# A change to a kernel

A Trainium2 kernel in raw Bass. Each change is traced through the code before it is run; then its result is given, and at the end why.

## The inputs

From the reference program:

~~~python
D_MODEL = 1024
BATCH = 1
SEQ = 1024
DEPTH = 1
MEM_LEN = 256
HEAD_DIM = 64
SWA_HEADS = 8
SWA_KV_HEADS = 2
WINDOW = 128
BLOCK = 128
N_BUCKETS = 32
MAX_DISTANCE = 128
GLA_HEADS = 4
GLA_DK = 32
GLA_DV = 64
GLA_RANK = 16
GLA_TAU = 16.0
GLA_CHUNK = 32
MEM_HEADS = 4
D_FF = 2816
EPS = 1e-6
SWA_Q_W = SWA_HEADS * HEAD_DIM
SWA_KV_W = SWA_KV_HEADS * HEAD_DIM
GLA_QK_W = GLA_HEADS * GLA_DK
GLA_V_W = GLA_HEADS * GLA_DV
MEM_Q_W = MEM_HEADS * HEAD_DIM
MIX_W = SWA_Q_W + GLA_V_W + MEM_Q_W
IN_SIZES = (SWA_Q_W, SWA_KV_W, SWA_KV_W, GLA_QK_W, GLA_QK_W, GLA_V_W, GLA_V_W, GLA_RANK, MEM_Q_W)
IN_W = SWA_Q_W + 2 * SWA_KV_W + 2 * GLA_QK_W + 2 * GLA_V_W + GLA_RANK + MEM_Q_W
kernel_name = "hymba_swa_sink_gla_memxattn_macaron"
_drawn_inputs = setup_inputs
def setup_inputs(seed: int = 0) -> dict:
    key = jax.random.key(seed)
    ks = jax.random.split(key, 24)
    L, D = DEPTH, D_MODEL
    return {
        "x": _normal(ks[0], (BATCH, SEQ, D), 1.0),
        "mem": _normal(ks[1], (BATCH, MEM_LEN, D), 1.0),
        "ffn1_norm": _gain(ks[2], (L, D)),
        "ffn1_w_gate": _normal(ks[3], (L, D, D_FF), D ** -0.5),
        "ffn1_w_up": _normal(ks[4], (L, D, D_FF), D ** -0.5),
        "ffn1_w_down": _normal(ks[5], (L, D_FF, D), D_FF ** -0.5),
        "mix_norm": _gain(ks[6], (L, D)),
        "mem_norm": _gain(ks[7], (L, D)),
        "w_in": _normal(ks[8], (L, D, IN_W), D ** -0.5),
        "w_mem_kv": _normal(ks[9], (L, D, 2 * MEM_Q_W), D ** -0.5),
        "swa_q_norm": _gain(ks[10], (L, HEAD_DIM)),
        "swa_k_norm": _gain(ks[11], (L, HEAD_DIM)),
        "swa_sinks": _normal(ks[12], (L, SWA_HEADS), 0.5),
        "rel_bias": _normal(ks[13], (N_BUCKETS, SWA_HEADS), 0.2),
        "gla_w_gate_up": _normal(ks[14], (L, GLA_RANK, GLA_QK_W), GLA_RANK ** -0.5),
        "gla_b_gate": _normal(ks[15], (L, GLA_QK_W), 0.01),
        "gla_out_norm": _gain(ks[16], (L, GLA_DV)),
        "mem_q_norm": _gain(ks[17], (L, HEAD_DIM)),
        "mem_k_norm": _gain(ks[18], (L, HEAD_DIM)),
        "w_out": _normal(ks[19], (L, MIX_W, D), MIX_W ** -0.5),
        "ffn2_norm": _gain(ks[20], (L, D)),
        "ffn2_w_gate": _normal(ks[21], (L, D, D_FF), D ** -0.5),
        "ffn2_w_up": _normal(ks[22], (L, D, D_FF), D ** -0.5),
        "ffn2_w_down": _normal(ks[23], (L, D_FF, D), D_FF ** -0.5),
    }
def setup_inputs(seed=0):
    import zlib
    import numpy as np
    out = dict(_drawn_inputs(seed))
    spreads = {}
    factors = {'mem_norm': 8.0,
     'swa_q_norm': 8.0,
     'swa_k_norm': 8.0,
     'swa_sinks': 64.0,
     'rel_bias': 13.095,
     'gla_b_gate': 43.909,
     'gla_out_norm': 11.306,
     'mem_q_norm': 8.0,
     'mem_k_norm': 8.0,
     'ffn2_norm': 3.103}
    for name, (base, spread) in spreads.items():
        noise = np.random.default_rng([zlib.crc32(name.encode()), seed]).standard_normal(out[name].shape)
        drawn = base * np.exp(spread * noise) if base else spread * noise
        out[name] = __import__('jax').numpy.asarray(drawn.astype(out[name].dtype))
    for name, factor in factors.items():
        out[name] = (out[name] * factor).astype(out[name].dtype)
    return out
~~~

## The kernel

This version passes the check below. Parts that the changes do not touch are left out, as marked.

~~~python
from contextlib import ExitStack
import itertools
import numpy as np
import concourse.bass as bass
from concourse import mybir
F32 = mybir.dt.float32
F32R = mybir.dt.float32r
U8 = mybir.dt.uint8
ALU = mybir.AluOpType
ACT = mybir.ActivationFunctionType
AX = mybir.AxisListType
P = 128
D = 1024
T = 1024
KT = D // P
HALF = 512
# ... lines 17 to 20 left out
KB = 1024
# ... lines 22 to 24 left out
HEAD = 64
SWA_HEADS = 8
# ... lines 27 to 30 left out
GLA_DK, GLA_DV, GLA_RANK, GLA_TAU = 32, 64, 16, 16.0
LEVELS = 8
SPLITS = LEVELS - 1
# ... lines 34 to 45 left out
def split_product(nc, out, w_hi, w_lo, x_hi, x_lo, first, last, resumed=False):
    nc.tensor.matmul(out, w_hi, x_hi, start=first, stop=False, skip_group_check=resumed)
    nc.tensor.matmul(out, w_hi, x_lo, start=False, stop=False, skip_group_check=resumed)
    return nc.tensor.matmul(out, w_lo, x_hi, start=False, stop=last, skip_group_check=resumed)
def build(nc, x_in, mem_in, w_gate1, w_up1, w_down1, w_proj, w_mem, w_out, w_gate2, w_up2, w_down2, gains_in,
# ... lines 51 to 53 left out
    with ctx:
        sb = lambda name, shape, dt=F32: ctx.enter_context(nc.sbuf_tensor(name, shape, dt))
        sem = lambda name: ctx.enter_context(nc.semaphore(name))
# ... lines 57 to 66 left out
        sinks = sb("sinks", [P, SWA_HEADS])
# ... lines 68 to 71 left out
        masks = sb("masks", [P, SPLITS, HEAD], U8)
        rstd_tok = sb("rstd_tok", [P, KT + 2])
        places = itertools.count()
        def place(at, *tensors):
            skip = [(f"skip{next(places)}", [P, at // 4], F32)] if at else []
            return phase(*skip, *tensors)[len(skip):]
        xT, hT_hi, hT_lo = place(0, ("xT", [P, KT, T], F32), ("hT_hi", [P, KT, T], F32R), ("hT_lo", [P, KT, T], F32R))
        qg, kg = zip(*[place((48 + 32 * i) * KB, (f"qg{i}", [P, SPLITS, P], F32), (f"kg{i}", [P, SPLITS, P], F32))
# ... lines 80 to 85 stand in the diff
        act_dram = nc.dram_tensor("act_dram", (len(PARTS) * PAIRS * P, HALF), F32, kind="Internal").ap()
        x_dram = nc.dram_tensor("x_dram", (D, T), F32, kind="Internal").ap()
        his, los, raws = {}, {}, {}
        for c, r in enumerate(PARTS):
            his[r], los[r] = place((32 + 16 * c) * KB, (f"hi{r}", [P, KK, HALF], F32R), (f"lo{r}", [P, KK, HALF], F32R))
            raws[r] = place((40 + 16 * c) * KB, (f"raw{r}", [P, KK, HALF], F32))[0]
        los["B22"] = place(24 * KB, ("loB22_head", [P, KK, HALF], F32R))[0]
        his["B12"], los["B12"] = his["T4"], his["T3"]
        ring8 = place(196 * KB, ("ring8", [P, 2, HALF], F32R))[0]
        ring, w_raw = place(144 * KB, ("ring", [P, RING, 2, HALF], F32R), ("w_raw", [P, 2, 4, HALF], F32))
# ... lines 96 to 112 left out
        qT, mqT = place(96 * KB, ("qT", [P, 4, T], F32), ("mqT", [P, 2, T], F32))
        kT, mkT, mv, vg, gqk, log_a, ggT = place(
            144 * KB, ("kT", [P, T], F32), ("mkT", [P, 2, MEM], F32), ("mv", [P, 2, 2 * P], F32),
            ("vg", [P, NB, 3 * P], F32), ("gqk", [P, 2, T], F32), ("log_a", [P, NB, P], F32), ("ggT", [P, 2, T], F32))
        p_hi, p_lo = place(120 * KB, ("p_hi", [P, 3, D], F32R), ("p_lo", [P, 3, D], F32R))
# ... lines 118 to 127 left out
        A_T = (A_T0, A_T1)
        bias, Pg0 = place(184 * KB, ("bias", [P, SWA_HEADS, 2 * P], F32), ("Pg0", [P, 4, 2 * P], F32))
        P_of = [Pg0[:], Pg1[:], rstd[:].rearrange("p (h k) -> p h k", h=4)]
        PT = (glu, PT1, glu)
        ps = ctx.enter_context(nc.psum_tensor("ps", [P, 8, HALF], F32))
        BANK_X, BANK_Y, BANK_BIAS, BANK_NORM = (0, 2), (1, 3), 4, 6
        DOWN_X, DOWN_Y = 4, 0
# ... lines 135 to 138 left out
        mem_landed, bias_stored, bias_landed = sem("mem_landed"), sem("bias_stored"), sem("bias_landed")
# ... lines 140 to 152 left out
        scored, probs_ready, inverted, scaled, turned, pt_ready, values_done, shifted, sums_ready = [sem(n) for n in (
            "scored probs_ready inverted scaled turned pt_ready values_done shifted sums_ready").split()]
        (biased, swa_hi_ready, swa_lo_ready, mem_y_hi_ready, mem_y_lo_ready, spans_landed, span_summed, decay_ready, q_gated,
         k_gated, edge_ready, diag_set, level_ready, level_taken, k_hat_turned, k_hat_copied, kv_ready, state_ready,
         state_spread, o_ready, o_copied) = [sem(n) for n in (
# ... lines 158 to 191 left out
        def upper(t, l):
            s = P >> (l + 1)
            return t.rearrange("p (a u c) -> p a u c", u=2, c=s)[:, :, 1, :]
# ... lines 195 to 197 left out
        def wait(eng, s, value):
            if isinstance(value, int) and value <= 0:
                return
            eng.wait_ge(s, value)
# ... lines 202 to 235 left out
        def x_in_place(dve, f, h, m):
            if f == 0:
                dve.wait_ge(x_landed[4 * h + m // 2], 16)
            else:
                dve.wait_ge(out_added, out_count(2 * m + h))
                dve.wait_ge(proj_ready, NG + 2 * KT)
# ... lines 242 to 315 left out
        def head_tensor(pe, f):
            b = Base(f)
            for part_i, r in enumerate(HEAD_PARTS[:4]):
                h = int(r[2]) - 1
                for u in range(4 * (int(r[1]) - 1), 4 * int(r[1])):
# ... lines 321 to 323 left out
                    for k in range(KK):
                        if first:
                            pe.wait_ge(part_ready, part_count(f, r, k))
                        kc = slice(k * P, (k + 1) * P)
# ... lines 328 to 424 left out
        def ffn_tensor(pe, f):
            b = Base(f)
            def body(i, first, last):
                n = b.pair + i
                for pos, (name, r) in enumerate(PRODUCTS):
                    for x in range(2):
# ... lines 431 to 448 left out
                        bank = (BANK_X if name in ("P1", "P6", "P7", "P4") else BANK_Y)[x]
                        for k in range(KK):
                            if first and x == 0:
                                pe.wait_ge(part_ready, part_count(f, r, k))
                            kc = slice(k * P, (k + 1) * P)
# ... lines 454 to 477 left out
        def ffn_scalar(act, f):
# ... lines 479 to 512 left out
            def op(i, s, last):
                to = ahead(i, s, last)
# ... lines 515 to 561 left out
        def ffn_vector(dve, f):
# ... lines 563 to 593 left out
            def op(i, s, last):
                to = ahead(i, s, last)
# ... lines 596 to 723 left out
        EVICTS = {"P1": (0, 0, 0, DOWN_X), "P2": (4, 0, 0, DOWN_Y), "P6": (8, 0, 1, DOWN_X), "P7": (12, 1, 1, DOWN_X),
# ... lines 725 to 742 left out
        def down_tensor(pe, f):
            b = Base(f)
            for p, (name, r) in enumerate(DOWN_PRODUCTS):
                bank = DOWN_X if name in ("P1", "P6", "P7", "P4") else DOWN_Y
# ... lines 747 to 777 left out
        def down_vector(dve, f):
# ... lines 779 to 781 left out
            for q in range(DOWN_STEPS):
# ... lines 783 to 788 left out
                if q % PAIRS == PAIRS - 1 and name != "P5":
                    n, mh, h, bank = EVICTS[name]
# ... lines 791 to 865 left out
        def spans_pool(pool):
# ... lines 867 to 869 left out
            for l in range(2, LEVELS):
                pool.wait_ge(span_built, l - 1)
                nc.gpsimd.tensor_tensor(at, at, masks_f[:, l, :], ALU.add).then_inc(span_built, 1)
            pool.wait_ge(span_built, SPLITS)
            for l in range(SPLITS):
                c = P >> (l + 1)
                mid = lower(at, l)[:, :, c - 1:c].to_broadcast([P, HEAD // c, c])
                nc.gpsimd.tensor_tensor(upper(spans_raw[:, l, :], l), upper(at, l), mid, ALU.subtract).then_inc(span_built, 1)
                nc.gpsimd.tensor_tensor(lower(spans_raw[:, l, :], l), mid, lower(at, l), ALU.subtract).then_inc(span_built, 1)
            pool.wait_ge(span_built, 3 * SPLITS)
# ... lines 880 to 901 left out
        def norm_root(act, n, halves=range(NHALF)):
            for h in halves:
                bank = ps[:, BANK_NORM + h, :]
                act.wait_ge(norm_summed, NHALF * n + h + 1)
                nc.scalar.activation(bank, bank, ACT.Sqrt, bias=eps[:, 0:1], scale=1.0 / D).then_inc(norm_rooted, 1)
# ... lines 907 to 914 left out
        def norm_hi(act, n, m, h):
# ... lines 916 to 918 left out
            nc.scalar.activation(part(hT_hi, m, h), part(xT, m, h), ACT.Copy,
                                 scale=gains[:, n, m:m + 1]).then_inc(h_hi_ready, 1)
# ... lines 921 to 934 left out
        def norm_vector(dve, n, m, h):
            dve.wait_ge(h_hi_ready, split_count(n, m, h))
            dve.wait_ge(op_ready, Base(0).down_op + 2 * 6 * PAIRS)
            nc.vector.scalar_tensor_tensor(out=part(hT_lo, m, h), in0=part(xT, m, h), scalar=gains[:, n, m:m + 1],
                                           in1=part(hT_hi, m, h).bitcast(F32), op0=ALU.mult,
                                           op1=ALU.subtract).then_inc(h_ready, 1)
        def norm_pool(pool, n):
            started = set()
            for m, h in square_steps(n):
# ... lines 944 to 950 left out
                if h not in started:
                    started.add(h)
                    nc.gpsimd.tensor_scalar(acc, glu[:, c % 2, :], 1.0, 1.0, ALU.mult, ALU.mult).then_inc(sumsq_added, 1)
                elif n == 1 or m < KT - 1:
                    pool.wait_ge(sumsq_added, c - 1)
                    nc.gpsimd.tensor_tensor(acc, acc, glu[:, c % 2, :], ALU.add).then_inc(sumsq_added, 1)
# ... lines 957 to 970 left out
        def unit_scalar(act, u):
            s = u % 3
            act.wait_ge(p_landed[s], 16 * (u // 3 + 1))
            if u < 3:
                act.wait_ge(masks_ready, SPLITS)
                act.wait_ge(spans_stored, 16)
            if u == NPROJ:
                act.wait_ge(span_summed, NB)
            if u == NPROJ + 1:
                act.wait_ge(values_done, unit_count(1, NB - 1))
            if u == NPROJ + 2:
                act.wait_ge(turned, unit_count(1, NB - 1))
            wait(act, proj_ready, unit_free(u))
            nc.scalar.activation(p_hi[:, s, :], p_raw[:, s, :], ACT.Copy).then_inc(p_hi_ready, 1)
        def unit_vector(dve, u, engine=None):
# ... lines 986 to 989 left out
            if NPROJ < u < NPROJ + 3:
                dve.wait_ge(o_ready, NB)
            (engine or nc.vector).tensor_tensor(p_lo[:, s, :], p_raw[:, s, :], p_hi[:, s, :].bitcast(F32),
                                    ALU.subtract).then_inc(p_ready, 1)
# ... lines 994 to 1004 left out
        NG = len(groups)
# ... lines 1006 to 1016 left out
        normed = [("mk0", 0), ("mk1", 0)] + [(n, h) for n in ("k", "q0", "q1", "q2", "q3", "mq0", "mq1")
# ... lines 1018 to 1035 left out
        def head_square(act, i, src, w):
            wait(act, head_summed, i - 1)
            nc.scalar.activation(head_buffer(i, w), src, ACT.Square).then_inc(head_squared, 1)
        def head_sum(pe, i, w):
            pe.wait_ge(head_squared, i + 1)
            wait(pe, head_normed, i - 1)
            nc.tensor.matmul(head_bank(i, w), head_ones[:, :], head_buffer(i, w), start=True,
                             stop=True).then_inc(head_summed, 1)
        def head_root(act, i, w):
            act.wait_ge(head_summed, i + 1)
            nc.scalar.activation(head_bank(i, w), head_bank(i, w), ACT.Sqrt, bias=eps[:, 0:1],
                                 scale=1.0 / HEAD).then_inc(head_rooted, 1)
        def head_norm(dve, i, at, gain, w):
            dve.wait_ge(head_rooted, i + 1)
            bank = head_bank(i, w)
            nc.vector.reciprocal(bank, bank).then_inc(head_inverted, 1)
            dve.wait_ge(head_inverted, i + 1)
# ... lines 1053 to 1058 stand in the diff
            n, h = groups[i - DELAY]
            if n == "glr":
                return ("gate", h)
            if (n, h) in normed:
                return ("norm", normed.index((n, h)))
            return None
        def proj_tensor(pe):
            for i, (n, h) in enumerate(groups):
                us = units_of(n)
                for u in us:
                    pe.wait_ge(p_ready, u + 1)
# ... lines 1070 to 1075 stand in the diff
                    kc = slice(k * P, (k + 1) * P)
                    if n == "v":
                        pe.wait_ge(h_ready, split_count(1, k, h // 4))
                        tok = slice(h * P, (h + 1) * P)
                        mm = split_product(nc, ps[:, i % 4, 0:3 * P], hT_hi[:, k, tok], hT_lo[:, k, tok],
                                           p_hi[:, 0:3, kc], p_lo[:, 0:3, kc], k == 0, k == KT - 1)
                    elif n == "mv":
                        tok = slice(h * P, (h + 1) * P)
                        mm = split_product(nc, ps[:, i % 4, 0:2 * P], memT_hi[:, k, tok], memT_lo[:, k, tok],
                                           p_hi[:, 0:2, kc], p_lo[:, 0:2, kc], k == 0, k == KT - 1)
                    elif n in ("mk0", "mk1"):
                        s = us[0] % 3
                        mm = split_product(nc, ps[:, i % 4, 0:MEM], p_hi[:, s, kc], p_lo[:, s, kc],
                                           memT_hi[:, k, :], memT_lo[:, k, :], k == 0, k == KT - 1)
# ... lines 1090 to 1096 stand in the diff
                    pe.wait_ge(sumsq_added, sumsq_count(1))
                    pe.wait_ge(down_added, Base(1).evict)
                    for t in range(NB):
                        mm = nc.tensor.matmul(ps[:, 5, t:t + 1], rstd[:, t * P:(t + 1) * P], ones[:, 0:1],
# ... lines 1101 to 1115 left out
                if small and small[0] == "gate":
                    g = small[1]
                    pe.wait_ge(proj_taken, gi[("glr", g)] + 1)
# ... lines 1119 to 1123 left out
                elif small:
                    j = small[1]
                    if j < 2:
                        pe.wait_ge(gate_summed, 2)
# ... lines 1128 to 1135 left out
        def mem_split_scalar(act):
            act.wait_ge(mem_landed, 16)
            for k in range(KT):
                nc.scalar.activation(memT_hi[:, k, :], memT[:, k, :], ACT.Copy,
                                     scale=mem_gain[:, k:k + 1]).then_inc(mem_hi_ready, 1)
        def mem_split_vector(dve):
            for k in range(KT):
                dve.wait_ge(mem_hi_ready, k + 1)
                nc.vector.scalar_tensor_tensor(out=memT_lo[:, k, :], in0=memT[:, k, :], scalar=mem_gain[:, k:k + 1],
                                               in1=memT_hi[:, k, :].bitcast(F32), op0=ALU.mult,
                                               op1=ALU.subtract).then_inc(mem_lo_ready, 1)
        def proj_scalar(act):
            mem_split_scalar(act)
            act.wait_ge(tok_summed, 1)
            nc.scalar.activation(ps[:, 5, 0:KT], ps[:, 5, 0:KT], ACT.Sqrt, bias=eps[:, 0:1],
                                 scale=1.0 / D).then_inc(mem_rooted, 1)
# ... lines 1152 to 1155 left out
            nc.scalar.activation(ps[:, 5, KT:KT + 2], ps[:, 5, KT:KT + 2], ACT.Sqrt, bias=eps[:, 0:1],
                                 scale=1.0 / D).then_inc(mem_rooted, 1)
            nc.scalar.activation(ps[:, 4, 0:MEM], ps[:, 4, 0:MEM], ACT.Sqrt, bias=eps[:, 0:1],
                                 scale=1.0 / D).then_inc(mem_rooted, 1)
            for i, (n, h) in enumerate(groups):
                for u in prefetch.get(i, []):
                    unit_scalar(act, u)
                if (n, h) in normed:
                    j = normed.index((n, h))
                    act.wait_ge(proj_taken, i + 1)
# ... lines 1166 to 1169 left out
                if small and small[0] == "gate":
                    g = small[1]
                    bank = ps[:, 4 + g, :]
                    act.wait_ge(gate_min, g + 1)
                    nc.scalar.activation(bank, bank, ACT.Abs).then_inc(gate_log, 1)
                    act.wait_ge(gate_log, 3 * g + 1)
                    nc.scalar.activation(bank, bank, ACT.Exp, scale=-1.0).then_inc(gate_log, 1)
                    act.wait_ge(gate_log, 3 * g + 2)
                    nc.scalar.activation(bank, bank, ACT.Ln, bias=ones[:, 0:1]).then_inc(gate_log, 1)
                elif small:
                    head_root(act, small[1], width(small[1]))
        def proj_vector(dve):
# ... lines 1182 to 1185 left out
            for i, (n, h) in enumerate(groups):
                if i == 3:
                    norm_recip(dve, 1)
                if i == NB - 1:
                    dve.wait_ge(mem_rooted, 3)
                    nc.vector.reciprocal(rstd_tok[:, KT:KT + 2], ps[:, 5, KT:KT + 2]).then_inc(mem_normed, 1)
                    nc.vector.reciprocal(memT[:, 0, :], ps[:, 4, 0:MEM]).then_inc(mem_normed, 1)
# ... lines 1193 to 1200 stand in the diff
                elif n == "mv":
                    ins = nc.vector.tensor_scalar(mv[:, h, :], bank[:, 0:2 * P], rstd_tok[:, KT + h:KT + h + 1], None,
                                                  ALU.mult)
                elif n in ("mk0", "mk1"):
                    ins = nc.vector.tensor_tensor(mkT[:, int(n[2]), :], bank[:, 0:MEM], memT[:, 0, :], ALU.mult)
                elif n == "gq":
                    ins = nc.vector.scalar_tensor_tensor(out=gqk[:, 0, cols], in0=bank, scalar=float(GLA_DK) ** -0.5,
                                                         in1=rstd[:, cols], op0=ALU.mult, op1=ALU.mult)
                elif n == "glr":
                    ins = nc.vector.tensor_tensor(glu[0:GLA_RANK, h, :], bank[0:GLA_RANK, :],
# ... lines 1211 to 1217 left out
                ins.then_inc(proj_taken, 1)
                small = delayed(i)
                if small and small[0] == "gate":
# ... lines 1221 to 1230 left out
                    nc.vector.tensor_tensor(la, la, of, ALU.subtract).then_inc(gate_summed, 1)
# ... lines 1232 to 1234 left out
                if i == gi[("q0", 0)]:
                    dve.wait_ge(diag_summed, 1)
                    nc.vector.tensor_copy(diag_of[:].rearrange("p t h -> p (t h)"), ps[:, 6, 0:NB * GLA_HEADS]
                                          ).then_inc(diag_taken, 1)
# ... lines 1239 to 1241 left out
        def blk(n):
            return slice(n * P, (n + 1) * P)
        def band(n):
            return slice(P, 2 * P) if n == 0 else slice(0, 2 * P)
        def key_tiles(n, u):
            return (1,) if n == 0 and u < 2 else (0, 1)
        SCORE_BANK = (0, 2, 0)
        TURN_BANK = (2, 4, 4)
        VALUE_BANK, O_BANK, LEVEL_BANK, SPAN_BANK = 6, 7, 4, 2
        def swa_head(c):
            return 4 * (c // 2 % 2) + 2 * (c // 4) + c % 2
        def unit_count(u, n):
            return 3 * n + u + 1
        def probs_count(u, n):
# ... lines 1256 to 1275 stand in the diff
                    for a in range(2):
                        r = slice(a * HEAD, (a + 1) * HEAD)
# ... lines 1278 to 1292 stand in the diff
                wait(pe, pt_ready, unit_count(2, n - 1))
# ... lines 1294 to 1305 stand in the diff
                if u == 0:
                    pe.wait_ge(biased, 8 * n + 8)
                elif u == 1:
                    pe.wait_ge(level_taken, SPLITS * (n + 1))
                else:
                    pe.wait_ge(pt_ready, unit_count(1, n))
                for kt in key_tiles(n, u):
                    for i in range(4):
                        tr = nc.tensor.transpose(ps[:, TURN_BANK[u] + kt, i * P:(i + 1) * P],
                                                 P_of[u][:, i, kt * P:(kt + 1) * P], ident[:, :])
                tr.then_inc(turned, 1)
            def turn_k_hat(n):
                pe.wait_ge(edge_ready, n + 1)
                pe.wait_ge(level_taken, SPLITS * (n + 1))
                nc.tensor.transpose(ps[:, VALUE_BANK, 0:P], edges[:, n % 2, 1, :], ident[:, :]).then_inc(k_hat_turned, 1)
# ... lines 1321 to 1327 left out
            def gla_out(n):
                pe.wait_ge(level_taken, SPLITS * (n + 1))
                pe.wait_ge(edge_ready, n + 1)
# ... lines 1331 to 1337 left out
                mm.then_inc(o_ready, 1)
            def values(u, n):
                pe.wait_ge(pt_ready, unit_count(u, n))
# ... lines 1341 to 1349 left out
            def mem_values(n):
                pe.wait_ge(pt_ready, unit_count(2, n))
                pe.wait_ge(o_copied, n + 1)
                for t in range(2):
                    for kt in range(2):
                        for a in range(2):
                            r = slice(a * HEAD, (a + 1) * HEAD)
                            at = 2 * P + t * P
                            mm = nc.tensor.matmul(ps[r, O_BANK, at:at + P], mv[:, kt, (2 * t + a) * HEAD:(2 * t + a + 1) * HEAD],
# ... lines 1359 to 1377 stand in the diff
                turn(1, n)
                if more:
# ... lines 1380 to 1386 stand in the diff
                values(1, n)
                mem_values(n)
        def mix_scalar(act):
            def gate_decays(n):
                act.wait_ge(span_summed, n + 1)
                wait(act, q_gated, n)
# ... lines 1393 to 1406 stand in the diff
                for i in range(4):
                    p, c = P_of[u][:, i, band(n)], 4 * u + i
                    nc.scalar.activation(p, p, ACT.Exp, bias=shift[:, c:c + 1], accum_out=row_sum[:, c:c + 1]
                                         ).then_inc(probs_ready, 1)
                act.wait_ge(shifted, 5 * n + 2 * u + 2)
                nc.scalar.activation(sink_exp[:, 4 * u:4 * u + 4], sink_shift[:, 4 * u:4 * u + 4], ACT.Exp
                                     ).then_inc(probs_ready, 1)
            def mem_exps(n):
                act.wait_ge(shifted, 5 * n + 5)
                wait(act, turned, unit_count(2, n - 1))
                for i in range(4):
                    c = 8 + i
                    nc.scalar.activation(P_of[2][:, i, :], ps[:, SCORE_BANK[2] + i // 2, (i % 2) * MEM:(i % 2 + 1) * MEM],
                                         ACT.Exp, bias=shift[:, c:c + 1], accum_out=row_sum[:, c:c + 1]
                                         ).then_inc(probs_ready, 1)
            def pt_copy(u, n):
                act.wait_ge(turned, unit_count(u, n))
                if u == 0:
                    wait(act, values_done, unit_count(2, n - 1))
                elif u == 1:
                    wait(act, values_done, unit_count(1, n - 1))
                else:
                    act.wait_ge(values_done, unit_count(0, n))
                tiles = key_tiles(n, u)
                at = slice(tiles[0], 2)
                nc.scalar.activation(PT[u][:, at, :], ps[:, TURN_BANK[u] + tiles[0]:TURN_BANK[u] + 2, :], ACT.Copy
                                     ).then_inc(pt_ready, 1)
            def k_hat_copy(n):
                act.wait_ge(k_hat_turned, n + 1)
                wait(act, kv_ready, n)
                nc.scalar.activation(k_hat_tok[:], ps[:, VALUE_BANK, 0:P], ACT.Copy).then_inc(k_hat_copied, 1)
            def o_copy(n):
                act.wait_ge(o_ready, n + 1)
                nc.scalar.activation(gqk[:, :, blk(n)], ps[:, O_BANK, 0:2 * P].rearrange("p (j t) -> p j t", j=2), ACT.Copy
                                     ).then_inc(o_copied, 1)
            def swa_hi(n):
                act.wait_ge(values_done, unit_count(1, n))
                nc.scalar.activation(hT_hi[:, 0:4, blk(n)], ps[:, VALUE_BANK, :].rearrange("p (j t) -> p j t", j=4), ACT.Copy
                                     ).then_inc(swa_hi_ready, 1)
            def mem_hi(n):
# ... lines 1447 to 1453 stand in the diff
                more = n + 1 < NB
                exps(1, n)
                mem_exps(n)
                pt_copy(0, n)
# ... lines 1458 to 1460 left out
                else:
                    nc.scalar.activation(ggT[:], ggT[:], ACT.Silu).then_inc(out_gate_ready, 1)
                    act.wait_ge(level_ready, NB - 1)
# ... lines 1464 to 1471 left out
                        head_root(act, GLA_OUT + c, HALF)
                pt_copy(2, n)
                swa_hi(n)
                if not more:
# ... lines 1476 to 1497 stand in the diff
                nc.vector.tensor_reduce(shift[:, 8:12], ps[:, SCORE_BANK[2]:SCORE_BANK[2] + 2, :].rearrange(
                    "p a (b k) -> p (a b) k", k=MEM), AX.X, ALU.max, negate=True).then_inc(shifted, 1)
            def denominators(u, n):
                hs = slice(4 * u, 4 * u + 4)
                dve.wait_ge(probs_ready, probs_count(u, n))
                nc.vector.tensor_tensor(row_sum[:, hs], row_sum[:, hs], sink_exp[:, hs], ALU.add).then_inc(sums_ready, 1)
                dve.wait_ge(sums_ready, 2 * n + u + 1)
                wait(dve, scaled, scaled_count(u, n - 1))
                nc.vector.reciprocal(row_inv[:, hs], row_sum[:, hs]).then_inc(inverted, 1)
            def mem_denominators(n):
# ... lines 1508 to 1525 stand in the diff
                for l in range(SPLITS):
                    c = P >> (l + 1)
                    a = HEAD // c
                    to = A_T[n % 2][:].rearrange("p h (a u c) -> p h a u c", u=2, c=c)[:, :, :, 1, :]
                    mask = masks[:, l, :].rearrange("p (a c) -> p a c", c=c).unsqueeze(1).to_broadcast([P, GLA_HEADS, a, c])
                    got = ps[:, LEVEL_BANK:LEVEL_BANK + GLA_HEADS, l * HEAD:(l + 1) * HEAD].rearrange(
                        "p h (a c) -> p h a c", c=c)
                    if l:
                        dve.wait_ge(level_taken, SPLITS * n + l)
                    nc.vector.copy_predicated(to, mask, got).then_inc(level_taken, 1)
            def update_state(n):
# ... lines 1537 to 1540 left out
                dve.wait_ge(decay_ready, 4 * n + 3)
                nc.vector.scalar_tensor_tensor(out=state[:], in0=state[:], scalar=chunk_decay[:, n:n + 1],
                                               in1=ps[:, VALUE_BANK, P:P + GLA_DV], op0=ALU.mult, op1=ALU.add
                                               ).then_inc(state_ready, 1)
            def swa_lo(n):
                dve.wait_ge(swa_hi_ready, n + 1)
                nc.vector.tensor_tensor(hT_lo[:, 0:4, blk(n)], ps[:, VALUE_BANK, :].rearrange("p (j t) -> p j t", j=4),
                                        hT_hi[:, 0:4, blk(n)].bitcast(F32), ALU.subtract).then_inc(swa_lo_ready, 1)
            def mem_lo(n):
                dve.wait_ge(mem_y_hi_ready, n + 1)
# ... lines 1551 to 1574 stand in the diff
                if not more:
                    unit_vector(dve, NPROJ)
                mem_lo(n)
                if more:
# ... lines 1579 to 1582 left out
        def mix_pool(pool):
            def set_diagonal(n):
                wait(pool, o_ready, n - 1)
                nc.gpsimd.tensor_tensor(A_T[n % 2][:], ident[:].unsqueeze(1).to_broadcast([P, GLA_HEADS, P]),
                                        diag_of[:, n, :].unsqueeze(2).to_broadcast([P, GLA_HEADS, P]), ALU.mult
                                        ).then_inc(diag_set, 1)
# ... lines 1589 to 1595 stand in the diff
                pool.wait_ge(inverted, unit_count(u, n))
                at = band(n) if u < 2 else slice(0, MEM)
                for i in range(4):
                    p = P_of[u][:, i, at]
                    nc.gpsimd.tensor_scalar(p, p, row_inv[:, 4 * u + i:4 * u + i + 1], 1.0, ALU.mult, ALU.mult
                                            ).then_inc(scaled, 1)
            def spread_state(n):
                pool.wait_ge(state_ready, n + 1)
                pool.wait_ge(o_ready, n + 1)
# ... lines 1605 to 1615 stand in the diff
                if n:
                    spread_state(n - 1)
                scale(2, n)
                if n + 1 < NB:
                    set_diagonal(n + 1)
                    gate_k(n + 1)
        def gla_item(c):
            j, h = c % 2, c // 2
            cols = slice(h * HALF, (h + 1) * HALF)
            return j, cols, gqk[:, j, cols]
        def gla_hi(act, c):
            j, cols, at = gla_item(c)
            act.wait_ge(gla_gated, c + 1)
            nc.scalar.activation(hT_hi[:, 4 + j, cols], at, ACT.Copy).then_inc(gla_hi_ready, 1)
        def gla_norm(dve, c):
            j, cols, at = gla_item(c)
            head_norm(dve, GLA_OUT + c, at, head_gains[:, 4:5], HALF)
            dve.wait_ge(head_normed, GLA_OUT + c + 1)
            dve.wait_ge(out_gate_ready, 1)
            nc.vector.tensor_tensor(at, at, ggT[:, j, cols], ALU.mult).then_inc(gla_gated, 1)
        def gla_lo(dve, c):
            j, cols, at = gla_item(c)
            dve.wait_ge(gla_hi_ready, c + 1)
            nc.vector.tensor_tensor(hT_lo[:, 4 + j, cols], at, hT_hi[:, 4 + j, cols].bitcast(F32),
                                    ALU.subtract).then_inc(gla_lo_ready, 1)
        def out_tensor(pe):
            def product(g, tiles):
# ... lines 1643 to 1646 left out
                for k in tiles:
# ... lines 1648 to 1651 left out
                    kc = slice(k * P, (k + 1) * P)
# ... lines 1653 to 1658 left out
            pe.wait_ge(head_normed, GLA_OUT + 1)
            for g in range(4):
                if g == 3:
                    pe.wait_ge(head_normed, GLA_OUT + 2)
# ... lines 1663 to 1700 left out
        def out_vector(dve):
# ... lines 1702 to 1710 left out
            for i, g in enumerate(OUT_ORDER):
# ... lines 1712 to 1717 left out
                dve.wait_ge(proj_ready, NG + i + 1)
# ... lines 1719 to 1740 left out
        def _(sp):
# ... lines 1742 to 1758 left out
            sp.dma_start(bias[:], skewed.rearrange("h (p u) -> p h u", u=ROW - 1)[:, :, 0:2 * P]).then_inc(bias_landed, 16)
            sp.wait_ge(proj_ready, last_group[PROJ.index("mq1")])
            sp.dma_start(spans[:], spans_dram).then_inc(spans_landed, 16)
            sp.wait_ge(biased, 8 * NB)
            unit_sync(sp, NPROJ)
            sp.wait_ge(turned, unit_count(0, NB - 1))
# ... lines 1765 to 1784 left out
        def _(pool):
# ... lines 1786 to 1789 left out
            pool.dma_start(bias_dram.rearrange("(h p u) -> h p u", h=SWA_HEADS, p=P),
                           bias_row[:].unsqueeze(1).to_broadcast([SWA_HEADS, P, ROW])).then_inc(bias_stored, 16)
# ... lines 1792 to 1794 left out
            pool.wait_ge(proj_taken, gi[("gq", 1)] + 1)
            nc.gpsimd.tensor_tensor(ggT[:, 0, :], gqk[:, 0, :], gqk[:, 1, :], ALU.mult).then_inc(diag_product, 1)
# ... lines 1797 to 1943 left out
    at = {"q": 0, "k": 512, "v": 640, "gq": 768, "gk": 896, "gv": 1024, "gg": 1280, "glr": 1536, "mq": 1552}
# ... lines 1945 to 1987 left out
~~~

## The check

Each version is built for the chip and then run in the instruction-level simulator with its race detector on. The run must end, and the outputs must be finite and agree with the reference within bounds. A version can fail by a data race, a semaphore race, a deadlock, NaN or inf, wrong values, a read of memory that it has not written, or a refusal by the build. The simulator fills memory that was never written with NaN and refuses most reads of bytes that still belong to an earlier tile.

## Change 1, to the kernel above

~~~diff
--- before.py
+++ after.py
@@ -80,6 +80,8 @@
                        for i in range(2)])
         state_heads = place(55 * KB, ("state_heads", [P, GLA_HEADS, GLA_DV], F32))[0]
         gla_squares = place(48 * KB, ("gla_square0", [P, HALF], F32), ("gla_square1", [P, HALF], F32))
+        qg_first = place(128 * KB, ("qg_first", [P, SPLITS, P], F32))[0]
+        kg_first = place(196 * KB, ("kg_first", [P, SPLITS, P], F32))[0]
         glu, rstd = place(196 * KB, ("glu", [P, NHALF, HALF], F32), ("rstd", [P, T], F32))
         spans_dram = nc.dram_tensor("spans_dram", (P, LEVELS, P), F32, kind="Internal").ap()
         bias_dram = nc.dram_tensor("bias_dram", (SWA_HEADS * P * ROW,), F32, kind="Internal").ap()
@@ -1053,6 +1055,8 @@
             nc.vector.scalar_tensor_tensor(out=at, in0=at, scalar=gain, in1=bank, op0=ALU.mult, op1=ALU.mult
                                            ).then_inc(head_normed, 1)
         DELAY = 2
+        def proj_bank(i):
+            return i % 4 if i < NG - 2 else 6 + i - (NG - 2)
         def delayed(i):
             if i - DELAY < 0:
                 return None
@@ -1070,6 +1074,13 @@
                 if i < 4:
                     pe.wait_ge(down_added, x_final(0, i, 1))
                 wait(pe, proj_taken, i - 3)
+                if i == NG - 2:
+                    pe.wait_ge(diag_taken, 1)
+                if i == NG - 1:
+                    spans_of(pe, 0)
+                    pe.wait_ge(proj_taken, NG - 2)
+                    pe.wait_ge(head_normed, len(normed))
+                    scores(pe, 0, 0)
                 if n in ("mv", "mk0", "mk1"):
                     pe.wait_ge(mem_split, 2)
                 for k in range(KT):
@@ -1090,7 +1101,7 @@
                     else:
                         s = us[0] % 3
                         cols = slice(h * HALF, (h + 1) * HALF)
-                        mm = split_product(nc, ps[:, i % 4, :], p_hi[:, s, kc], p_lo[:, s, kc],
+                        mm = split_product(nc, ps[:, proj_bank(i), :], p_hi[:, s, kc], p_lo[:, s, kc],
                                            hT_hi[:, k, cols], hT_lo[:, k, cols], k == 0, k == KT - 1)
                 mm.then_inc(proj_ready, 1)
                 if i == 1:
@@ -1193,8 +1204,13 @@
                     dve.wait_ge(mem_normed, 3)
                 for u in prefetch.get(i, []):
                     unit_vector(dve, u)
+                if i == NG - 1:
+                    dve.wait_ge(bias_landed, 16)
+                    bias_max(dve, 0, 0)
+                    gate_q(dve, 0)
+                    gate_edges(dve, 0)
                 dve.wait_ge(proj_ready, i + 1)
-                bank = ps[:, i % 4, :]
+                bank = ps[:, proj_bank(i), :]
                 cols = slice(h * HALF, (h + 1) * HALF)
                 if n == "v":
                     ins = nc.vector.tensor_scalar(vg[:, h, :], bank[:, 0:3 * P], rstd_tok[:, h:h + 1], None, ALU.mult)
@@ -1256,20 +1272,63 @@
             return 14 * n + min(5 * u + 5, 14)
         def scaled_count(u, n):
             return 12 * n + 4 * u + 4
+        def qg_of(n):
+            return qg[n % 2] if n else qg_first
+        def kg_of(n):
+            return kg[n % 2] if n else kg_first
+        def span_bank(n):
+            return SPAN_BANK if n else LEVEL_BANK
+        def scores(pe, u, n):
+            if u == 0:
+                wait(pe, probs_ready, probs_count(2, n - 1))
+            else:
+                wait(pe, decay_ready, 4 * n + 4)
+            keys = slice(n * P - P + band(n).start, n * P + P)
+            for jj in range(2):
+                for g in range(2):
+                    r = slice(g * HEAD, (g + 1) * HEAD)
+                    at = slice(jj * 2 * P + band(n).start, (jj + 1) * 2 * P)
+                    mm = nc.tensor.matmul(ps[:, SCORE_BANK[u] + g, at], qT[r, 2 * u + jj, blk(n)], kT[r, keys],
+                                          start=True, stop=True)
+            mm.then_inc(scored, 1)
+        def spans_of(pe, n):
+            wait(pe, pt_ready, unit_count(0, n - 1))
+            if n == 0:
+                pe.wait_ge(spans_landed, 16)
+                pe.wait_ge(gate_summed, 2)
+            for c in range(2):
+                mm = nc.tensor.matmul(ps[:, span_bank(n) + c, :], log_a[:, n, :], spans[:, 4 * c:4 * c + 4, :],
+                                      start=True, stop=True)
+            mm.then_inc(span_summed, 1)
+        def bias_max(dve, u, n):
+            dve.wait_ge(scored, unit_count(u, n))
+            wait(dve, turned, unit_count(u, n - 1))
+            for i in range(4):
+                c = 4 * u + i
+                s = ps[:, SCORE_BANK[u] + i // 2, (i % 2) * 2 * P + band(n).start:(i % 2 + 1) * 2 * P]
+                nc.vector.tensor_tensor_reduce(out=P_of[u][:, i, band(n)], in0=s, in1=bias[:, swa_head(c), band(n)], scale=1.0,
+                                               scalar=sinks[:, swa_head(c):swa_head(c) + 1], op0=ALU.add, op1=ALU.max,
+                                               accum_out=row_max[:, c:c + 1]).then_inc(biased, 1)
+            dve.wait_ge(biased, 8 * n + 4 * u + 4)
+            hs = slice(4 * u, 4 * u + 4)
+            nc.vector.tensor_scalar(shift[:, hs], row_max[:, hs], -1.0, None, ALU.mult).then_inc(shifted, 1)
+            own = sinks[:].rearrange("p (g u j) -> p g u j", g=2, u=2)[:, :, u, :]
+            two = lambda t: t[:, hs].rearrange("p (g j) -> p g j", g=2)
+            nc.vector.tensor_tensor(two(sink_shift), own, two(row_max), ALU.subtract
+                                    ).then_inc(shifted, 1)
+        def gate_q(dve, n):
+            dve.wait_ge(decay_ready, 4 * n + 2)
+            wait(dve, level_ready, n - 1)
+            nc.vector.tensor_tensor(qg_of(n)[:], decays[:, 0:SPLITS, :],
+                                    gqk[:, 0, blk(n)].unsqueeze(1).to_broadcast([P, SPLITS, P]), ALU.mult
+                                    ).then_inc(q_gated, 1)
+        def gate_edges(dve, n):
+            dve.wait_ge(decay_ready, 4 * n + 4)
+            wait(dve, o_ready, n - 1)
+            wait(dve, k_hat_turned, n - 1)
+            nc.vector.tensor_tensor(edges[:, n % 2, :, :], decays[:, SPLITS:SPLITS + 2, :], gqk[:, :, blk(n)], ALU.mult
+                                    ).then_inc(edge_ready, 1)
         def mix_tensor(pe):
-            def scores(u, n):
-                if u == 0:
-                    wait(pe, probs_ready, probs_count(2, n - 1))
-                else:
-                    wait(pe, decay_ready, 4 * n + 4)
-                keys = slice(n * P - P + band(n).start, n * P + P)
-                for jj in range(2):
-                    for g in range(2):
-                        r = slice(g * HEAD, (g + 1) * HEAD)
-                        at = slice(jj * 2 * P + band(n).start, (jj + 1) * 2 * P)
-                        mm = nc.tensor.matmul(ps[:, SCORE_BANK[u] + g, at], qT[r, 2 * u + jj, blk(n)], kT[r, keys],
-                                              start=True, stop=True)
-                mm.then_inc(scored, 1)
             def mem_scores(n):
                 wait(pe, biased, 8 * n + 4)
                 for t in range(2):
@@ -1278,15 +1337,6 @@
                         mm = nc.tensor.matmul(ps[:, SCORE_BANK[2] + a, t * MEM:(t + 1) * MEM], mqT[r, t, blk(n)],
                                               mkT[r, t, :], start=True, stop=True)
                 mm.then_inc(scored, 1)
-            def spans_of(n):
-                wait(pe, pt_ready, unit_count(0, n - 1))
-                if n == 0:
-                    pe.wait_ge(spans_landed, 16)
-                    pe.wait_ge(gate_summed, 2)
-                for c in range(2):
-                    mm = nc.tensor.matmul(ps[:, SPAN_BANK + c, :], log_a[:, n, :], spans[:, 4 * c:4 * c + 4, :],
-                                          start=True, stop=True)
-                mm.then_inc(span_summed, 1)
             def levels(n):
                 pe.wait_ge(q_gated, n + 1)
                 pe.wait_ge(k_gated, n + 1)
@@ -1294,12 +1344,14 @@
                 wait(pe, swa_lo_ready, n)
                 wait(pe, mem_y_lo_ready, n)
                 wait(pe, o_copied, n)
+                if n == 0:
+                    pe.wait_ge(decay_ready, 4)
                 for l in range(SPLITS):
                     c = P >> (l + 1)
                     for h in range(GLA_HEADS):
                         r = slice(h * GLA_DK, (h + 1) * GLA_DK)
                         to = ps[:, LEVEL_BANK + h, l * HEAD:(l + 1) * HEAD].rearrange("p (a c) -> p a c", c=c)
-                        mm = nc.tensor.matmul(to, kg[n % 2][r, l, :], upper(qg[n % 2][r, l, :], l), start=True, stop=True)
+                        mm = nc.tensor.matmul(to, kg_of(n)[r, l, :], upper(qg_of(n)[r, l, :], l), start=True, stop=True)
                 mm.then_inc(level_ready, 1)
             def turn(u, n):
                 pe.wait_ge(scaled, scaled_count(u, n))
@@ -1359,19 +1411,17 @@
                                                   PT[2][:, kt, (2 * a + t) * P:(2 * a + t + 1) * P],
                                                   start=kt == 0, stop=kt == 1)
                 mm.then_inc(values_done, 1)
-            pe.wait_ge(proj_taken, NG)
-            pe.wait_ge(head_normed, len(normed))
-            scores(0, 0)
-            spans_of(0)
-            scores(1, 0)
+            scores(pe, 1, 0)
             for n in range(NB):
                 more = n + 1 < NB
                 mem_scores(n)
+                if n == 0:
+                    pe.wait_ge(proj_taken, NG)
                 levels(n)
                 turn(0, n)
                 if more:
-                    scores(0, n + 1)
-                    spans_of(n + 1)
+                    scores(pe, 0, n + 1)
+                    spans_of(pe, n + 1)
                 else:
                     head_sum(pe, GLA_OUT, HALF)
                     head_sum(pe, GLA_OUT + 1, HALF)
@@ -1380,7 +1430,7 @@
                     turn_k_hat(n)
                 gla_out(n)
                 if more:
-                    scores(1, n + 1)
+                    scores(pe, 1, n + 1)
                     key_values(n)
                 turn(2, n)
                 values(0, n)
@@ -1393,14 +1443,14 @@
                 wait(act, k_gated, n)
                 wait(act, edge_ready, n)
                 total = span_end[:, n:n + 1]
-                nc.scalar.activation(total, ps[:, SPAN_BANK + 1, HALF - 1:HALF], ACT.Copy, scale=1.0 / GLA_TAU
+                nc.scalar.activation(total, ps[:, span_bank(n) + 1, HALF - 1:HALF], ACT.Copy, scale=1.0 / GLA_TAU
                                      ).then_inc(decay_ready, 1)
                 nc.scalar.activation(decays[:, 0:SPLITS + 1, :],
-                                     ps[:, SPAN_BANK:SPAN_BANK + 2, :].rearrange("p b (l t) -> p (b l) t", t=P), ACT.Exp,
+                                     ps[:, span_bank(n):span_bank(n) + 2, :].rearrange("p b (l t) -> p (b l) t", t=P), ACT.Exp,
                                      scale=1.0 / GLA_TAU).then_inc(decay_ready, 1)
                 act.wait_ge(decay_ready, 4 * n + 1)
                 nc.scalar.activation(chunk_decay[:, n:n + 1], total, ACT.Exp).then_inc(decay_ready, 1)
-                nc.scalar.activation(decays[:, SPLITS + 1, :], ps[:, SPAN_BANK + 1, 3 * P:4 * P], ACT.Exp, bias=total,
+                nc.scalar.activation(decays[:, SPLITS + 1, :], ps[:, span_bank(n) + 1, 3 * P:4 * P], ACT.Exp, bias=total,
                                      scale=-1.0 / GLA_TAU).then_inc(decay_ready, 1)
             def exps(u, n):
                 act.wait_ge(shifted, 5 * n + 2 * u + 1)
@@ -1447,7 +1497,6 @@
                 act.wait_ge(values_done, unit_count(2, n))
                 nc.scalar.activation(hT_hi[:, 6:8, blk(n)], ps[:, O_BANK, 2 * P:4 * P].rearrange("p (j t) -> p j t", j=2),
                                      ACT.Copy).then_inc(mem_y_hi_ready, 1)
-            act.wait_ge(proj_taken, NG)
             gate_decays(0)
             exps(0, 0)
             for n in range(NB):
@@ -1476,22 +1525,6 @@
                     unit_scalar(act, NPROJ)
                 mem_hi(n)
         def mix_vector(dve):
-            def bias_max(u, n):
-                dve.wait_ge(scored, unit_count(u, n))
-                wait(dve, turned, unit_count(u, n - 1))
-                for i in range(4):
-                    c = 4 * u + i
-                    s = ps[:, SCORE_BANK[u] + i // 2, (i % 2) * 2 * P + band(n).start:(i % 2 + 1) * 2 * P]
-                    nc.vector.tensor_tensor_reduce(out=P_of[u][:, i, band(n)], in0=s, in1=bias[:, swa_head(c), band(n)], scale=1.0,
-                                                   scalar=sinks[:, swa_head(c):swa_head(c) + 1], op0=ALU.add, op1=ALU.max,
-                                                   accum_out=row_max[:, c:c + 1]).then_inc(biased, 1)
-                dve.wait_ge(biased, 8 * n + 4 * u + 4)
-                hs = slice(4 * u, 4 * u + 4)
-                nc.vector.tensor_scalar(shift[:, hs], row_max[:, hs], -1.0, None, ALU.mult).then_inc(shifted, 1)
-                own = sinks[:].rearrange("p (g u j) -> p g u j", g=2, u=2)[:, :, u, :]
-                two = lambda t: t[:, hs].rearrange("p (g j) -> p g j", g=2)
-                nc.vector.tensor_tensor(two(sink_shift), own, two(row_max), ALU.subtract
-                                        ).then_inc(shifted, 1)
             def mem_max(n):
                 dve.wait_ge(scored, unit_count(2, n))
                 wait(dve, probs_ready, probs_count(2, n - 1))
@@ -1508,18 +1541,6 @@
                 dve.wait_ge(probs_ready, probs_count(2, n))
                 wait(dve, scaled, scaled_count(2, n - 1))
                 nc.vector.reciprocal(row_inv[:, 8:12], row_sum[:, 8:12]).then_inc(inverted, 1)
-            def gate_q(n):
-                dve.wait_ge(decay_ready, 4 * n + 2)
-                wait(dve, level_ready, n - 1)
-                nc.vector.tensor_tensor(qg[n % 2][:], decays[:, 0:SPLITS, :],
-                                        gqk[:, 0, blk(n)].unsqueeze(1).to_broadcast([P, SPLITS, P]), ALU.mult
-                                        ).then_inc(q_gated, 1)
-            def gate_edges(n):
-                dve.wait_ge(decay_ready, 4 * n + 4)
-                wait(dve, o_ready, n - 1)
-                wait(dve, k_hat_turned, n - 1)
-                nc.vector.tensor_tensor(edges[:, n % 2, :, :], decays[:, SPLITS:SPLITS + 2, :], gqk[:, :, blk(n)], ALU.mult
-                                        ).then_inc(edge_ready, 1)
             def take_levels(n):
                 dve.wait_ge(level_ready, n + 1)
                 dve.wait_ge(diag_set, n + 1)
@@ -1551,24 +1572,22 @@
                 nc.vector.tensor_tensor(hT_lo[:, 6:8, blk(n)],
                                         ps[:, O_BANK, 2 * P:4 * P].rearrange("p (j t) -> p j t", j=2),
                                         hT_hi[:, 6:8, blk(n)].bitcast(F32), ALU.subtract).then_inc(mem_y_lo_ready, 1)
-            dve.wait_ge(bias_landed, 16)
-            bias_max(0, 0)
-            gate_q(0)
-            bias_max(1, 0)
             denominators(0, 0)
+            bias_max(dve, 1, 0)
             mem_max(0)
             for n in range(NB):
                 more = n + 1 < NB
-                gate_edges(n)
+                if n:
+                    gate_edges(dve, n)
                 denominators(1, n)
                 take_levels(n)
                 if more:
-                    bias_max(0, n + 1)
+                    bias_max(dve, 0, n + 1)
                 mem_denominators(n)
                 if more:
                     update_state(n)
-                    gate_q(n + 1)
-                    bias_max(1, n + 1)
+                    gate_q(dve, n + 1)
+                    bias_max(dve, 1, n + 1)
                 else:
                     gla_norm(dve, 0)
                 swa_lo(n)
@@ -1589,7 +1608,7 @@
             def gate_k(n):
                 pool.wait_ge(decay_ready, 4 * n + 2)
                 wait(pool, level_ready, n - 1)
-                nc.gpsimd.tensor_tensor(kg[n % 2][:], decays[:, 0:SPLITS, :],
+                nc.gpsimd.tensor_tensor(kg_of(n)[:], decays[:, 0:SPLITS, :],
                                         gqk[:, 1, blk(n)].unsqueeze(1).to_broadcast([P, SPLITS, P]), ALU.mult
                                         ).then_inc(k_gated, 1)
             def scale(u, n):
@@ -1605,11 +1624,12 @@
                 nc.gpsimd.tensor_tensor(state_heads[:], state[:].unsqueeze(1).to_broadcast([P, GLA_HEADS, GLA_DV]),
                                         head_of[:].unsqueeze(2).to_broadcast([P, GLA_HEADS, GLA_DV]), ALU.mult
                                         ).then_inc(state_spread, 1)
+            pool.wait_ge(head_summed, len(normed))
+            gate_k(0)
             pool.wait_ge(proj_ready, NG)
             nc.gpsimd.memset(state[:], 0.0).then_inc(state_cleared, 1)
             pool.wait_ge(diag_taken, 1)
             set_diagonal(0)
-            gate_k(0)
             for n in range(NB):
                 scale(0, n)
                 scale(1, n)
~~~

### Trace

1. The diff in order.
   - New views: `qg_first` at 128 KB and `kg_first` at 196 KB, 7*128*4 = 3584 bytes each.
   - `proj_bank(i)`: banks 6 and 7 for the last two projection groups.
   - PE: a `diag_taken` wait at `NG-2`. At `NG-1` it issues `spans_of(pe, 0)`, two waits and `scores(pe, 0, 0)` before the last group.
   - DVE: `bias_max(0,0)`, `gate_q(0)` and `gate_edges(0)` run before taking the last group.
   - `span_bank(0)` becomes 4 (banks 4 and 5); it was 2.
   - Helpers are hoisted, and `levels(0)` gains `decay_ready >= 4` and `proj_taken >= NG`.
   - ACT loses `wait_ge(proj_taken, NG)`.
   - In mix_vector, `denominators(0,0)` moves ahead of `bias_max(1,0)`.
   - Pool: `gate_k(0)` moves up behind `head_summed >= len(normed)`.

2. Group order. In `proj_vector`, `i == 3` and `i == NB - 1` prepare norms and `bank[:, 0:3*P]` is the v form, so the v groups appear to come first. `proj_scalar` has no tail after its loop and `delayed(i)` looks two groups back, so every normed group has index at most NG-3. The diagonal product uses `ggT[:, 0, :]` as scratch before q0, so gg comes after that. The last two groups are therefore gg groups. With gg0 and gg1 as two halves each, the final four are gg and (mq1,1) is NG-5; the list itself is left out.

3. Does `qg_first` overwrite weights in use? `p_hi` starts at 120 KB with 4 KB per slot, so 128 to 131.5 KB is slot 2. Counting mk 2, mv 2, v/gv 3, gq, gk, glr, k, q 4, mq 2, gg 2 gives 19 units, so the last unit, 18, is in slot 0. Slot 2 holds unit 17, last read by group NG-3. `gate_q(0)` waits `decay_ready >= 2`, which follows `span_summed >= 1`, issued on PE after group NG-2. Matmuls complete in program order, so this closes.

4. Does `kg_first` (196 to 199.5 KB, over `glu`) meet another user? `gate_k(0)` waits for all head sums and for `decay_ready >= 2`. The next writer is `pt_copy(0,0)` into `PT[0]` = `glu`. It waits `turned >= 1`, which PE issues after `levels(0)` has read `kg_first`. Ordered. Slot 2 of `p_hi` is rewritten by unit 20 only after `values_done` of n = 7.

5. Could the early mix work deadlock? SP starts the spans load at `proj_ready >= last_group[mq1]`, about NG-4, and PE has already signalled NG-1 groups when it waits. `head_normed >= len(normed)`: the last head sum is issued at iteration NG-3, before this wait. DVE at iteration NG-1 needs `scored >= 1` and `decay_ready >= 4`. ACT reaches `gate_decays(0)` without `proj_taken`, and issues all four increments after `span_summed`. PE does not need `proj_taken >= NG-1` before the last group. No cycle appears in the printed lines.

6. Score banks. `scores(pe,0,0)` writes banks 0 and 1 after `proj_taken >= NG-2`, so groups 0 to NG-3 are taken. Groups NG-2 and NG-1 are in banks 6 and 7. `scores(pe,1,0)` writes banks 2 and 3, equally free. `levels(0)` writes banks 4 to 7 after `proj_taken >= NG` and `decay_ready >= 4`; both the last groups and the spans have then been read. `mem_scores(0)` waits `biased >= 4`. `P_of[2]` is `rstd`, still read by the last group on DVE, but `mem_exps(0)` waits `shifted >= 5`, later on the DVE queue. All of these hold.

7. Now `spans_of(pe, 0)`, writing banks 4 and 5. Its waits are `spans_landed >= 16` and `gate_summed >= 2`; the `pt_ready` wait has value -2 and is skipped. `pe.wait_ge(head_normed, len(normed))` stands after it. Who else uses banks 4 and 5? The gate uses `ps[:, 4 + g, :]`. `proj_tensor` makes the head sums with j < 2 wait `gate_summed >= 2`, a PE wait that protects their PSUM target from the gate. `wait(pe, head_normed, i - 1)` says two banks alternate. So `head_bank` appears to be 4 and 5, though its definition is left out.

8. Numbers, with L = `len(normed)`. Head sum L-1 is issued on PE at iteration NG-3 after `head_normed >= L-2`. Norms L-2 and L-1 may both be open. `head_root` on ACT then reads and writes the bank, and `head_norm` on DVE does `reciprocal(bank, bank)` and reads it once more. DVE does norm L-1 in iteration NG-3, after increment NG-2 of `proj_taken`.

9. What does PE know before the span matmuls? At i = NG-1 it waited `proj_taken >= NG-4`, meaning DVE took group NG-5 only. That precedes norms L-2 and L-1. `diag_taken` comes from the q0 iteration, far earlier. `spans_landed` carries a `proj_ready` fact of about NG-4. `p_ready` for the last unit comes from a prefetch whose schedule is left out; unit 15's slot is free after mq0, so it would normally run well before the last norm. Nothing printed orders the span matmul after the last ACT and DVE accesses of banks 4 and 5. In the version before the change, the `head_normed` wait stood ahead of everything and spans went to banks 2 and 3.

10. Is the conclusion dependent on `head_bank`? If it were 6 and 7, group NG-2 would write bank 6 behind only `proj_taken >= NG-5` and `diag_taken`, again with no `head_normed` wait. Either pair meets an unordered write. The Trainium skill's PSUM page says a TensorE write and a VectorE or ScalarE access to the same bank and quadrant at once is a collision, so disjoint timing must be guaranteed by semaphores.

11. `denominators(0,0)` before `bias_max(1,0)`: it waits `probs_count(0,0)` = 5, produced by `exps(0,0)` from `shifted` 1 and 2, both already issued. It closes.

12. Weighing: the overlays, score banks and cycles close. `spans_of(pe, 0)` writes banks 4 and 5 ahead of the wait for the last head norms, and no other printed wait replaces it. The forecast is a race on the PSUM bank between the span matmul and the last `head_root` or `head_norm`. The remaining doubt is the omitted `head_bank` and prefetch schedule.

Verdict before the run: it fails with a data race (chance of passing: 20 in 100).

### Result

The version failed with a data race.

~~~text
PsumBankConflict: PSUM bank conflict (core 0): PE WRITE(ps) and the earlier DVE WRITE(ps) both use PSUM bank 4, partitions 0-31, and nothing orders them: the earlier instruction is DVE instruction #680 and engine PE is only synchronized with DVE instructions through #678.
Prior Instruction I-5665 : DVE Reciprocal wait:S[head_rooted]>=15 out=[dt.float32@ps_set+2048:[[4096, 128], [1, 512]]] in=[dt.float32@ps_set+2048:[[4096, 128], [1, 512]]]  update:S[head_inverted]++1
Current Instruction I-10365 :  PE Matmult wait:S[gate_summed]>=2 out=[dt.float32@ps_set+2048:[[4096, 128], [1, 512]]] in=[dt.float32@spans_set:[[1024, 128], [1, 512]], dt.float32@log_a_set:[[1024, 128], [1, 128]]] start_tensor_calc=True stop_tensor_calc=True tile_size=(128, 128) tile_position=(0, 0) 
~~~

## Trying a fix

Steps 7 to 9 found it. `head_rooted>=15` identifies head norm 14, index L-2 of 16. Its DVE `Reciprocal` #680 writes bank 4; PE knows DVE only through #678 when `spans_of(pe, 0)` writes there. The `head_normed` wait must come first.

~~~diff
--- before.py
+++ after.py
@@ -1078,7 +1078,7 @@
                     pe.wait_ge(diag_taken, 1)
                 if i == NG - 1:
-                    spans_of(pe, 0)
                     pe.wait_ge(proj_taken, NG - 2)
                     pe.wait_ge(head_normed, len(normed))
+                    spans_of(pe, 0)
                     scores(pe, 0, 0)
                 if n in ("mv", "mk0", "mk1"):
~~~

All 16 head norms, with the roots before them, finish before the span matmuls touch banks 4 and 5. The moved lines add no wait, and DVE and ACT can reach those norms without the spans, so no cycle arises. Span and score work still precedes the last group. The remaining risk is a hidden overlay: `decays`, `edges` and `Pg0` are now written before the last group is taken, and some placements are left out. Chance of passing: 69 in 100.

The patched version passed the check.

The pass, in the simulator and not on a chip, confirms that `head_normed` ahead of `spans_of(pe, 0)` orders banks 4 and 5. The patch cures the fault and adds no wait. It gives up only the chance to start the first span matmuls before the last head norms end; spans and scores still come before the last group. Item 15, probably in bank 5, would have the same hazard and is covered by the same move.

## Why change 1 failed

The deciding rule is on the Trainium skill's PSUM page: two engines that use one bank and quadrant need ordering, and the hardware does not arbitrate. Before the change, `pe.wait_ge(head_normed, len(normed))` stood ahead of the spans, which went to banks 2 and 3. On a chip an overlap could raise `PSUM_COLLISION` and give wrong data; no chip run is shown.

The trace in hindsight. Steps 7 to 9 decided it. The message shows that item 14 uses bank 4. It fits a `normed` of 16 items, a count that rests on a list whose end is left out. A clash in bank 5 with item 15 is likely, not run by itself.

Step 2's order, step 7's `head_bank` and step 9's prefetch timing rested on left-out lines. The result settles bank 4 for item 14, and that no prefetch wait ordered it. Step 10's other case, banks 6 and 7, falls away.

The patched version keeps the overlays, the span and score banks and the early `gate_k(0)`. Its pass supports steps 3, 4, 6 and 11 in the simulator, and step 5's finding of no cycle, with the `head_normed` wait now ahead of the spans as well.

To carry over. When work is hoisted above a wait or moved to other PSUM banks, list the last reader and writer of each bank and quadrant it uses on every other engine, and find the waits already passed on the issuing engine that cover all of them.
